# Conditioning phase: the four modulation slabs get a PSUM bank each, and their matmuls, row copies and loads move to earlier places on the tensor, scalar and sync engines

A Trainium2 kernel in raw Bass, reviewed for correctness before it was run.

## The reference

~~~python
import math
import jax, jax.numpy as jnp
from jax import lax
import numpy as np
D_MODEL = 1024
BATCH = 1
SEQ = 512
DEPTH = 1
ATTN_HEADS = 16
ATTN_KV_HEADS = 4
ATTN_HEAD_DIM = 64
ATTN_Q_WIDTH = ATTN_HEADS * ATTN_HEAD_DIM
ATTN_KV_WIDTH = ATTN_KV_HEADS * ATTN_HEAD_DIM
WINDOW = 128
ATTN_BLOCK = 128
DN_HEADS = 8
DN_KEY_DIM = 128
DN_VAL_DIM = 128
DN_QK_WIDTH = DN_HEADS * DN_KEY_DIM
DN_V_WIDTH = DN_HEADS * DN_VAL_DIM
DN_CONV = 4
DN_CONV_CH = 2 * DN_QK_WIDTH + DN_V_WIDTH
DN_CHUNK = 64
PEER_HEADS = 8
PEER_N_KEYS = 128
PEER_N_EXPERTS = PEER_N_KEYS * PEER_N_KEYS
PEER_HALF = 128
PEER_QUERY_DIM = 2 * PEER_HALF
PEER_TOPK = 16
PEER_TOKEN_BLOCK = 128
IN_SIZES = (ATTN_Q_WIDTH, ATTN_KV_WIDTH, ATTN_KV_WIDTH,
            DN_QK_WIDTH, DN_QK_WIDTH, DN_V_WIDTH, DN_V_WIDTH, DN_HEADS, DN_HEADS,
            D_MODEL, D_MODEL)
IN_COLS = sum(IN_SIZES)
EPS = 1e-6
NEG = -1e30
kernel_name = 'hybrid_swa_gdn_peer_block'
def rms_norm(x, gain):
    xf = x.astype(jnp.float32)
    y = xf * lax.rsqrt(jnp.mean(xf * xf, axis=-1, keepdims=True) + EPS)
    return (y * gain.astype(jnp.float32)).astype(x.dtype)
def l2_norm(x):
    xf = x.astype(jnp.float32)
    return xf * lax.rsqrt(jnp.sum(xf * xf, axis=-1, keepdims=True) + EPS)
def split_points():
    pts, acc = [], 0
    for s in IN_SIZES[:-1]:
        acc += s
        pts.append(acc)
    return pts
def causal_depthwise_conv(x, w):
    k_len, ch = w.shape
    return lax.conv_general_dilated(
        x, w[:, None, :].astype(x.dtype), window_strides=(1,), padding=[(k_len - 1, 0)],
        dimension_numbers=('NWC', 'WIO', 'NWC'), feature_group_count=ch)
def sliding_window_attention(q, k, v, sinks):
    b, s = q.shape[:2]
    nb = s // ATTN_BLOCK
    grp = ATTN_HEADS // ATTN_KV_HEADS
    qb = q.reshape(b, nb, ATTN_BLOCK, ATTN_KV_HEADS, grp, ATTN_HEAD_DIM)
    def with_prev(t):
        t = t.reshape(b, nb, ATTN_BLOCK, ATTN_KV_HEADS, ATTN_HEAD_DIM)
        prev = jnp.pad(t[:, :-1], ((0, 0), (1, 0), (0, 0), (0, 0), (0, 0)))
        return jnp.concatenate([prev, t], axis=2)
    kk, vv = with_prev(k), with_prev(v)
    scores = jnp.einsum('bnqhgd,bnkhd->bnhgqk', qb, kk).astype(jnp.float32) * (ATTN_HEAD_DIM ** -0.5)
    qi = jnp.arange(ATTN_BLOCK)[:, None]
    kj = jnp.arange(2 * ATTN_BLOCK)[None, :]
    rel = qi + ATTN_BLOCK - kj
    band = (rel >= 0) & (rel < WINDOW)
    blk = jnp.arange(nb)[:, None, None]
    mask = band[None] & ((blk > 0) | (kj >= ATTN_BLOCK)[None])
    scores = jnp.where(mask[None, :, None, None], scores, NEG)
    sink = jnp.broadcast_to(sinks.astype(jnp.float32).reshape(1, 1, ATTN_KV_HEADS, grp, 1, 1),
                            scores.shape[:-1] + (1,))
    probs = jax.nn.softmax(jnp.concatenate([scores, sink], axis=-1), axis=-1)[..., :-1]
    out = jnp.einsum('bnhgqk,bnkhd->bnqhgd', probs.astype(v.dtype), vv)
    return out.reshape(b, s, ATTN_Q_WIDTH)
def gated_delta_rule(q, k, v, g, beta):
    b, s, h, dk = q.shape
    dv = v.shape[-1]
    nc, cl = s // DN_CHUNK, DN_CHUNK
    def chunks(t):
        return t.astype(jnp.float32).reshape(b, nc, cl, h, t.shape[-1]).transpose(0, 3, 1, 2, 4)
    qc = chunks(q) * (dk ** -0.5)
    kc, vc = chunks(k), chunks(v)
    betac = beta.astype(jnp.float32).reshape(b, nc, cl, h).transpose(0, 3, 1, 2)
    gc = jnp.cumsum(g.astype(jnp.float32).reshape(b, nc, cl, h).transpose(0, 3, 1, 2), axis=-1)
    k_beta = kc * betac[..., None]
    v_beta = vc * betac[..., None]
    tril = jnp.tril(jnp.ones((cl, cl), dtype=bool))
    strict = jnp.tril(jnp.ones((cl, cl), dtype=bool), -1)
    diff = gc[..., :, None] - gc[..., None, :]
    decay = jnp.where(tril, jnp.exp(jnp.where(tril, diff, 0.0)), 0.0)
    a_low = jnp.where(strict, jnp.einsum('bhncd,bhnsd->bhncs', k_beta, kc) * decay, 0.0)
    eye = jnp.eye(cl, dtype=jnp.float32)
    t_mat = lax.linalg.triangular_solve(eye + a_low, jnp.broadcast_to(eye, a_low.shape),
                                        left_side=True, lower=True)
    u = jnp.einsum('bhncs,bhnse->bhnce', t_mat, v_beta)
    w = jnp.einsum('bhncs,bhnsd->bhncd', t_mat, k_beta * jnp.exp(gc)[..., None])
    qk = jnp.einsum('bhncd,bhnsd->bhncs', qc, kc) * decay
    def step(state, inp):
        q_i, k_i, u_i, w_i, g_i, qk_i = inp
        v_new = u_i - jnp.einsum('bhcd,bhde->bhce', w_i, state)
        o = (jnp.einsum('bhcd,bhde->bhce', q_i * jnp.exp(g_i)[..., None], state)
             + jnp.einsum('bhcs,bhse->bhce', qk_i, v_new))
        g_last = g_i[..., -1]
        state = (state * jnp.exp(g_last)[..., None, None]
                 + jnp.einsum('bhcd,bhce->bhde', k_i * jnp.exp(g_last[..., None] - g_i)[..., None], v_new))
        return state, o
    xs = tuple(jnp.moveaxis(t, 2, 0) for t in (qc, kc, u, w, gc, qk))
    state0 = jnp.zeros((b, h, dk, dv), jnp.float32)
    _, o = lax.scan(step, state0, xs)
    return o.transpose(1, 0, 3, 2, 4).reshape(b, s, h, dv)
def peer(xn, w_q, sub_keys, u_tab, v_tab):
    b, s, d = xn.shape
    q = (xn @ w_q).reshape(b, s, PEER_HEADS, 2, PEER_HALF)
    scores = jnp.einsum('bshpd,hpkd->bshpk', q, sub_keys).astype(jnp.float32)
    top_s, top_i = lax.top_k(scores, PEER_TOPK)
    cand_s = (top_s[..., 0, :, None] + top_s[..., 1, None, :]).reshape(b, s, PEER_HEADS, PEER_TOPK * PEER_TOPK)
    cand_i = (top_i[..., 0, :, None] * PEER_N_KEYS + top_i[..., 1, None, :]).reshape(b, s, PEER_HEADS, PEER_TOPK * PEER_TOPK)
    best_s, best_pos = lax.top_k(cand_s, PEER_TOPK)
    idx = jnp.take_along_axis(cand_i, best_pos, axis=-1)
    gate = jax.nn.softmax(best_s, axis=-1)
    n_tok = b * s
    nblk = n_tok // PEER_TOKEN_BLOCK
    sel = PEER_HEADS * PEER_TOPK
    xt = xn.reshape(nblk, PEER_TOKEN_BLOCK, d)
    it = idx.reshape(nblk, PEER_TOKEN_BLOCK, sel)
    gt = gate.reshape(nblk, PEER_TOKEN_BLOCK, sel).astype(xn.dtype)
    def block(args):
        xb, ib, gb = args
        ub = jnp.take(u_tab, ib, axis=0)
        vb = jnp.take(v_tab, ib, axis=0)
        hid = jax.nn.gelu(jnp.einsum('td,ted->te', xb, ub), approximate=False)
        return jnp.einsum('te,ted->td', hid * gb, vb)
    return lax.map(block, (xt, it, gt)).reshape(b, s, d)
def setup_inputs(seed: int = 0) -> dict:
    key = jax.random.key(seed)
    ks = jax.random.split(key, 22)
    L, D = DEPTH, D_MODEL
    def nrm(k, shape, scale):
        return jax.random.normal(k, shape, jnp.float32) * scale
    dt = jnp.exp(jax.random.uniform(ks[11], (L, DN_HEADS), jnp.float32,
                                    minval=math.log(1e-3), maxval=math.log(1e-1)))
    return {
        'x': nrm(ks[0], (BATCH, SEQ, D), 1.0),
        'c': nrm(ks[1], (BATCH, D), 1.0),
        'w_ada': nrm(ks[2], (L, D, 6 * D), 0.5 * D ** -0.5),
        'b_ada': nrm(ks[3], (L, 6 * D), 0.02),
        'norm1_gain': 1.0 + nrm(ks[4], (L, D), 0.02),
        'w_in': nrm(ks[5], (L, D, IN_COLS), D ** -0.5),
        'attn_q_norm': 1.0 + nrm(ks[6], (L, ATTN_HEAD_DIM), 0.02),
        'attn_k_norm': 1.0 + nrm(ks[7], (L, ATTN_HEAD_DIM), 0.02),
        'attn_sinks': nrm(ks[8], (L, ATTN_HEADS), 1.0),
        'dn_conv_w': nrm(ks[9], (L, DN_CONV, DN_CONV_CH), DN_CONV ** -0.5),
        'dn_a_log': jnp.log(jax.random.uniform(ks[10], (L, DN_HEADS), jnp.float32, minval=1.0, maxval=16.0)),
        'dn_dt_bias': dt + jnp.log(-jnp.expm1(-dt)),
        'dn_out_norm': 1.0 + nrm(ks[12], (L, DN_VAL_DIM), 0.02),
        'w_attn_branch': nrm(ks[13], (L, ATTN_Q_WIDTH, D), ATTN_Q_WIDTH ** -0.5),
        'w_dn_branch': nrm(ks[14], (L, DN_V_WIDTH, D), DN_V_WIDTH ** -0.5),
        'w_out': nrm(ks[15], (L, D, D), D ** -0.5),
        'norm2_gain': 1.0 + nrm(ks[16], (L, D), 0.02),
        'peer_w_q': nrm(ks[17], (L, D, PEER_HEADS * PEER_QUERY_DIM), D ** -0.5),
        'peer_sub_keys': nrm(ks[18], (L, PEER_HEADS, 2, PEER_N_KEYS, PEER_HALF), PEER_HALF ** -0.5),
        'peer_u': nrm(ks[19], (L, PEER_N_EXPERTS, D), D ** -0.5),
        'peer_v': nrm(ks[20], (L, PEER_N_EXPERTS, D), PEER_HEADS ** -0.5),
    }
def reference(x, c, w_ada, b_ada, norm1_gain, w_in, attn_q_norm, attn_k_norm, attn_sinks,
              dn_conv_w, dn_a_log, dn_dt_bias, dn_out_norm, w_attn_branch, w_dn_branch, w_out,
              norm2_gain, peer_w_q, peer_sub_keys, peer_u, peer_v):
    b, s, _ = x.shape
    for l in range(DEPTH):
        mod = jax.nn.silu(c) @ w_ada[l] + b_ada[l]
        shift1, scale1, gate1, shift2, scale2, gate2 = [m[:, None, :] for m in jnp.split(mod, 6, axis=-1)]
        h = rms_norm(x, norm1_gain[l]) * (1.0 + scale1) + shift1
        proj = h @ w_in[l]
        aq, ak, av, dq, dk, dv, dz, dbeta, dalpha, gate_a, gate_b = jnp.split(proj, split_points(), axis=-1)
        qa = rms_norm(aq.reshape(b, s, ATTN_HEADS, ATTN_HEAD_DIM), attn_q_norm[l])
        ka = rms_norm(ak.reshape(b, s, ATTN_KV_HEADS, ATTN_HEAD_DIM), attn_k_norm[l])
        va = av.reshape(b, s, ATTN_KV_HEADS, ATTN_HEAD_DIM)
        y_a = sliding_window_attention(qa, ka, va, attn_sinks[l]) @ w_attn_branch[l]
        qkv = jax.nn.silu(causal_depthwise_conv(jnp.concatenate([dq, dk, dv], axis=-1), dn_conv_w[l]))
        cq, ck, cv = jnp.split(qkv, [DN_QK_WIDTH, 2 * DN_QK_WIDTH], axis=-1)
        qd = l2_norm(cq.reshape(b, s, DN_HEADS, DN_KEY_DIM))
        kd = l2_norm(ck.reshape(b, s, DN_HEADS, DN_KEY_DIM))
        vd = cv.reshape(b, s, DN_HEADS, DN_VAL_DIM)
        beta = jax.nn.sigmoid(dbeta.astype(jnp.float32))
        g = -jnp.exp(dn_a_log[l].astype(jnp.float32)) * jax.nn.softplus(
            dalpha.astype(jnp.float32) + dn_dt_bias[l].astype(jnp.float32))
        od = gated_delta_rule(qd, kd, vd, g, beta).astype(x.dtype)
        od = rms_norm(od, dn_out_norm[l]) * jax.nn.silu(dz.reshape(b, s, DN_HEADS, DN_VAL_DIM))
        y_b = od.reshape(b, s, DN_V_WIDTH) @ w_dn_branch[l]
        mix = (jax.nn.sigmoid(gate_a) * y_a + jax.nn.sigmoid(gate_b) * y_b) @ w_out[l]
        x = x + gate1 * mix
        h2 = rms_norm(x, norm2_gain[l]) * (1.0 + scale2) + shift2
        x = x + gate2 * peer(h2, peer_w_q[l], peer_sub_keys[l], peer_u[l], peer_v[l])
    return x
_drawn_inputs = setup_inputs
def setup_inputs(seed=0):
    import zlib
    import numpy as np
    out = dict(_drawn_inputs(seed))
    spreads = {}
    factors = {'b_ada': 3.849,
     'norm1_gain': 8.0,
     'attn_q_norm': 8.0,
     'attn_k_norm': 8.0,
     'attn_sinks': 64.0,
     'dn_a_log': 4.375,
     'dn_out_norm': 23.546,
     'norm2_gain': 48.871}
    for name, (base, spread) in spreads.items():
        noise = np.random.default_rng([zlib.crc32(name.encode()), seed]).standard_normal(out[name].shape)
        drawn = base * np.exp(spread * noise) if base else spread * noise
        out[name] = __import__('jax').numpy.asarray(drawn.astype(out[name].dtype))
    for name, factor in factors.items():
        out[name] = (out[name] * factor).astype(out[name].dtype)
    return out
~~~

## The kernel before

This version passed the check below.

Parts that the change does not touch are left out, as marked.

~~~python
from contextlib import ExitStack
import concourse.bass as bass
from concourse import mybir
F32 = mybir.dt.float32
F32R = mybir.dt.float32r
I32 = mybir.dt.int32
BF16 = mybir.dt.bfloat16
U32 = mybir.dt.uint32
ALU = mybir.AluOpType
ACT = mybir.ActivationFunctionType
AX = mybir.AxisListType.X
P = 128
KB = 1024
SEQ = 512
D = 1024
KC = D // P
NT = SEQ // P
QW, KVW = 1024, 256
NH, NKV, HD = 16, 4, 64
DNH, DNK = 8, 128
DNW = DNH * DNK
CHUNK = 64
NCH = SEQ // CHUNK
COL_K = QW
COL_V = QW + KVW
COL_DN = QW + 2 * KVW
COL_Z = COL_DN + 3 * DNW
COL_BA = COL_Z + DNW
COL_GA = COL_BA + 2 * DNH
COL_GB = COL_GA + D
PH, NKEY, TOPK = 8, 128, 16
PAIRS = ((0, 2, 16), (2, 4, 8), (4, 8, 4), (8, 16, 2))
NCAND = sum((a1 - a0) * nb for a0, a1, nb in PAIRS)
PAIR_KEYS = tuple((32 * (n > 0) + 16 * max(n - 1, 0) + nb * i) // nb for n, (a0, a1, nb) in enumerate(PAIRS)
                  for i in range(a1 - a0))
EPS = 1e-6
NEG = -1e30
LOWEST = -3.4e38
TD = SEQ - P
NA = 64
FIRST = 3
EARLY_FILL = 12
ADA_CHUNKS = (3, 7, 4, 6, 5, 0, 1, 2)
V_CHUNKS = (4, 5, 7, 3, 0, 6, 1, 2)
V_TERMS = [(k, x, y) for k in V_CHUNKS for x, y in ((1, 1), (0, 1), (1, 0))] + [(k, 0, 0) for k in V_CHUNKS]
LOG2E = 1.4426950408889634
LN2 = (0.693359375, -2.12194440e-4)
SLAB = 256
SLAB_BLOCKS = SLAB // P
BASE = 16640
class Count:
    def __init__(self, sem):
        self.sem, self.n, self.reg, self.per = sem, 0, None, 0
    def inc(self, ins):
        ins.then_inc(self.sem, 1)
        self.n += 1
        return ins
    def value(self):
        return self.n if self.reg is None else self.reg * self.per + self.n
    def enter(self, reg, per):
        self.reg, self.per, self.n0 = reg, per, self.n
    def leave(self, trips):
        assert self.n == self.n0 + self.per, (self.n - self.n0, self.per)
        self.n, self.reg = self.n0 + self.per * trips, None
def own(eng, count, ins):
    count.inc(ins)
    eng.wait_ge(count.sem, count.value())
class Memory:
    def __init__(self, nc, ctx):
        self.nc, self.ctx = nc, ctx
        self.bank = [ctx.enter_context(nc.psum_tensor(f"bank{i}", [P, 512], F32)) for i in range(8)]
        self.small_at = 0
        self.sems = []
    def at(self, name, shape, off, dt=F32):
        return self.nc.alloc_sbuf_tensor_at(name, shape, dt, offset=BASE + int(off * KB))
    def small(self, name, shape, dt=F32):
        n = 4
        for s in shape[1:]:
            n *= s
        off = self.small_at
        self.small_at += (n + 31) // 32 * 32
        assert self.small_at <= 16 * KB, name
        return self.nc.alloc_sbuf_tensor_at(name, shape, dt, offset=BASE + off)
    def sem(self, name):
        s = self.nc.alloc_semaphore(name)
        self.sems.append(s)
        return s
    def clear(self):
        self.nc.clear_and_free_semaphores(self.sems)
        self.nc.all_engine_barrier()
        self.sems = []
def constants(nc, m):
    m.ident = m.small("ident", [P, P])
    m.ones = m.small("ones", [P, P])
    m.cum = m.small("cum", [P, P])
    m.same = m.small("same", [P, P])
    m.strict = m.small("strict", [P, P])
    m.level = m.small("level", [P, 6, P])
    m.above = m.small("above", [P, P])
    m.amask = m.small("amask", [P, 2, 2 * P])
    m.carry = m.small("carry", [P, 1])
    m.iota = m.small("iota", [P, P])
    m.colA = m.small("colA", [P, 72])
    m.colB = m.small("colB", [P, 99])
    m.mod = m.small("mod", [P, 48])
    m.silu_c = m.small("silu_c", [P, KC])
    m.scaled1 = m.small("scaled1", [P, KC])
    m.scaled2 = m.small("scaled2", [P, KC])
    m.par = m.small("par", [P, 32])
    m.ba = m.small("ba", [P, NT, 16])
def phase_condition(nc, m, a, st):
    x_nat = m.at("x_nat", [P, NT, D], 16)
    xT = m.at("xT0", [P, KC, SEQ], 132)
    wada = [m.at(f"wada{i}", [P, KC, 512], off) for i, off in enumerate((96, 148, 164, 180))]
    ada_row = m.at("ada_row", [1, 4, 512], 196)
    rowsA = m.at("rowsA", [72, P], 114)
    rowsB = m.at("rowsB", [99, P], 114.5)
    par_row = m.at("par_row", [1, 32], 117)
    xi = m.at("xi", [P, P], 115, I32)
    yi = m.at("yi", [P, P], 115.5, I32)
    zi = m.at("zi", [P, P], 116, I32)
    gt = m.at("gt", [P, P], 116.5)
    sq = m.at("sq", [P, 2, SEQ], 118)
    rs = m.at("rs", [P, SEQ], 122)
    mean, newton = m.at("mean", [P, SEQ], 128), m.at("newton", [P, SEQ], 130)
    ht = m.at("ht", [P, 2, SEQ], 124)
    bank = m.bank
    s_small, s_x, s_wada = m.sem("c_small"), m.sem("c_x"), [m.sem(f"c_wada{i}") for i in range(4)]
    s_iota, s_ident = m.sem("c_iota"), m.sem("c_ident")
    s_xt, s_xtc = m.sem("c_xt"), m.sem("c_xtc")
    s_rows, s_cols, s_sc = m.sem("c_rows"), m.sem("c_cols"), m.sem("c_sc")
    s_ada, s_row, s_adac, s_modc = m.sem("c_ada"), m.sem("c_row"), m.sem("c_adac"), m.sem("c_modc")
    s_sq, s_ms, s_sqrt = m.sem("c_sq"), m.sem("c_ms"), m.sem("c_sqrt")
    s_h, s_xst, s_ht = m.sem("c_h"), m.sem("c_xst"), m.sem("c_ht")
    s_msr = m.sem("c_msr")
    s_split = m.sem("c_split")
    N_SMALL = 13
    wada_v = a["w_ada"].rearrange("o (k p) n -> p (o k) n", p=P)
    w_in = a["w_in"].rearrange("o (k p) n -> p (o k) n", p=P)
    ADA_SLABS = 2 * D // 512
    with nc.Block() as block:
        @block.sync
        def _(sp):
            def row(dst, src):
                sp.dma_start(dst, src).then_inc(s_small, 16)
            row(rowsA[0:8, :], a["c"].rearrange("o (r p) -> (o r) p", p=P))
            row(rowsA[8:16, :], a["norm1_gain"].rearrange("o (r p) -> (o r) p", p=P))
            row(rowsA[16:24, :], a["norm2_gain"].rearrange("o (r p) -> (o r) p", p=P))
            row(rowsA[24:72, :], a["b_ada"].rearrange("o (r p) -> (o r) p", p=P))
            row(rowsB[0:96, :], a["dn_conv_w"].rearrange("o j (r p) -> (o j r) p", p=P))
            row(rowsB[96:97, :], a["dn_out_norm"])
            for h in range(2):
                row(rowsB[97:98, 64 * h:64 * h + 64], a["attn_q_norm"])
                row(rowsB[98:99, 64 * h:64 * h + 64], a["attn_k_norm"])
            row(par_row[:, 0:16], a["attn_sinks"])
            row(par_row[:, 16:24], a["dn_a_log"])
            row(par_row[:, 24:32], a["dn_dt_bias"])
            sp.dma_start(wada[0][:], wada_v[:, :, 0:512]).then_inc(s_wada[0], 16)
            sp.dma_start(x_nat[:], a["x"].rearrange("o (t p) d -> p (o t) d", p=P)).then_inc(s_x, 16)
            for u in range(2):
                st.load(sp, 0, u, True, key_pieces(w_in, u))
            sp.dma_start(wada[2][:], wada_v[:, :, 1024:1536]).then_inc(s_wada[2], 16)
            for u in range(2):
                st.load(sp, 1, u, False, [(slice(0, SLAB), w_in[:, :, SLAB * u:SLAB * u + SLAB])])
        @block.gpsimd
        def _(pool):
            nc.gpsimd.memset(m.ident[:], 0.0).then_inc(s_iota, 1)
            nc.gpsimd.memset(m.ones[:], 1.0).then_inc(s_iota, 1)
            nc.gpsimd.memset(m.amask[:], 0.0).then_inc(s_iota, 1)
            nc.gpsimd.iota(xi[:], pattern=[[0, P]], base=0, channel_multiplier=1).then_inc(s_iota, 1)
            nc.gpsimd.iota(yi[:], pattern=[[1, P]], base=0, channel_multiplier=0).then_inc(s_iota, 1)
            pool.wait_ge(s_iota, 5)
            nc.gpsimd.affine_select(out=m.ident[:], in_=m.ident[:], compare_op=ALU.not_equal, fill=1.0, base=0,
                                    pattern=[[-1, P]], channel_multiplier=1).then_inc(s_ident, 1)
            for z in range(2):
                nc.gpsimd.affine_select(out=m.amask[:, z, P:2 * P], in_=m.amask[:, z, P:2 * P], compare_op=ALU.is_ge,
                                        fill=NEG, base=0, pattern=[[-1, P]], channel_multiplier=1).then_inc(s_ident, 1)
            nc.gpsimd.affine_select(out=m.amask[:, 1, 0:P], in_=m.amask[:, 1, 0:P], compare_op=ALU.is_gt,
                                    fill=NEG, base=0, pattern=[[1, P]], channel_multiplier=-1).then_inc(s_ident, 1)
            nc.gpsimd.memset(m.amask[:, 0, 0:P], NEG).then_inc(s_ident, 1)
        @block.tensor
        def _(pe):
            pe.wait_ge(s_ident, 1)
            pe.wait_ge(s_small, 16 * N_SMALL)
            pe.transpose(bank[2][:, 0:72], rowsA[:], m.ident[0:72, 0:72])
            pe.transpose(bank[2][:, 128:227], rowsB[:], m.ident[0:99, 0:99])
            pe.matmul(bank[3][:, 0:32], m.ones[0:1, :], par_row[:], start=True, stop=True).then_inc(s_rows, 1)
            def ada(j):
                pe.wait_ge(s_wada[j], 16)
                if j >= 2:
                    pe.wait_ge(s_row, j - 1)
                for n, k in enumerate(ADA_CHUNKS):
                    last = pe.matmul(bank[4 + j % 2][0:1, :], m.silu_c[:, k:k + 1], wada[j][:, k, :],
                                     start=(n == 0), stop=(n == KC - 1))
                last.then_inc(s_ada, 1)
            def columns(j):
                pe.wait_ge(s_row, j + 1)
                for c in range(4):
                    last = pe.matmul(bank[7][:, 4 * j + c:4 * j + c + 1], ada_row[:, j, P * c:P * c + P], m.ones[0:1, 0:1],
                                     start=True, stop=True)
                last.then_inc(s_adac, 1)
            pe.wait_ge(s_sc, 1)
            ada(0)
            pe.wait_ge(s_x, 16)
            for k in range(KC):
                if k >= 2:
                    pe.wait_ge(s_xtc, k - 1)
                for t in range(NT):
                    last = pe.transpose(bank[k % 2][:, P * t:P * t + P], x_nat[:, t, P * k:P * k + P], m.ident[:])
                last.then_inc(s_xt, 1)
            for k in range(KC):
                pe.wait_ge(s_sq, k + 1)
                last = pe.matmul(bank[6][:], m.ones[:], sq[:, k % 2, :], start=(k == 0), stop=(k == KC - 1))
                last.then_inc(s_ms, 1)
            for j in range(1, ADA_SLABS):
                ada(j)
                columns(j - 1)
            columns(ADA_SLABS - 1)
            pe.wait_ge(st.lo_done, 2)
            for k in range(KC):
                pe.wait_ge(s_split, k + 1)
                for i in range(FIRST):
                    cols = slice(P * (i % 2), P * (i % 2) + P)
                    pe.matmul(bank[i][:], st.hi[i // 2][:, k, cols], m.h_hi[:, k, :], start=(k == 0), stop=False)
                    pe.matmul(bank[i][:], st.hi[i // 2][:, k, cols], m.h_lo[:, k, :], start=False, stop=False)
                    last = pe.matmul(bank[i][:], st.lo[i // 2][:, k, cols], m.h_hi[:, k, :], start=False, stop=(k == KC - 1))
                    if k == KC - 1:
                        last.then_inc(st.ready, 1)
        @block.scalar
        def _(act):
            act.wait_ge(s_small, 16 * N_SMALL)
            for j in (1, 3):
                act.dma_start(wada[j][:], wada_v[:, :, 512 * j:512 * j + 512]).then_inc(s_wada[j], 16)
            act.wait_ge(s_cols, 1)
            nc.scalar.activation(m.silu_c[:], m.colA[:, 0:KC], ACT.Silu).then_inc(s_sc, 1)
            for k in range(KC):
                act.wait_ge(s_xtc, k + 1)
                if k >= 2:
                    act.wait_ge(s_ms, k - 1)
                nc.scalar.activation(sq[:, k % 2, :], xT[:, k, :], ACT.Square).then_inc(s_sq, 1)
            act.dma_start(m.xT_dram, xT[:].rearrange("p k n -> p (k n)")).then_inc(s_xst, 16)
            act.wait_ge(s_msr, 1)
            nc.scalar.activation(rs[:], rs[:], ACT.Sqrt).then_inc(s_sqrt, 1)
            for u in range(2):
                st.split_hi(act, u, u, 64, True)
            for j in range(ADA_SLABS):
                act.wait_ge(s_ada, j + 1)
                nc.scalar.activation(ada_row[:, j, :], bank[4 + j % 2][0:1, :], ACT.Copy).then_inc(s_row, 1)
            act.wait_ge(s_modc, 1)
            for k in range(KC):
                act.wait_ge(s_ht, k + 1)
                nc.scalar.activation(ht[:, k % 2, :], ht[:, k % 2, :], ACT.Identity, scale=m.scaled1[:, k:k + 1],
                                     bias=m.mod[:, k:k + 1]).then_inc(s_h, 1)
            act.wait_ge(s_xst, 16)
        @block.vector
        def _(dve):
            c = Count(m.sem("c_dve"))
            dve.wait_ge(s_iota, 5)
            own(dve, c, nc.vector.tensor_tensor(gt[:], xi[:], yi[:], ALU.is_gt))
            nc.vector.tensor_tensor(m.strict[:], yi[:], xi[:], ALU.is_gt)
            nc.vector.tensor_tensor(m.cum[:], yi[:], xi[:], ALU.is_ge)
            nc.vector.tensor_copy(m.iota[:], yi[:])
            own(dve, c, nc.vector.tensor_tensor(xi[:], xi[:], yi[:], ALU.bitwise_xor))
            for l in range(7):
                own(dve, c, nc.vector.tensor_scalar(zi[:], xi[:], l, None, ALU.logical_shift_right))
                if l < 6:
                    if l == 0:
                        nc.vector.tensor_scalar(m.above[:], zi[:], 1, None, ALU.is_equal)
                    own(dve, c, nc.vector.tensor_scalar(m.level[:, l, :], zi[:], 1, None, ALU.is_equal))
                    own(dve, c, nc.vector.tensor_tensor(m.level[:, l, :], m.level[:, l, :], gt[:], ALU.mult))
                    if l == 0:
                        own(dve, c, nc.vector.tensor_tensor(m.above[:], m.above[:], m.level[:, 0, :], ALU.subtract))
                else:
                    own(dve, c, nc.vector.tensor_scalar(m.same[:], zi[:], 0, None, ALU.is_equal))
                    nc.vector.tensor_tensor(m.strict[:], m.strict[:], m.same[:], ALU.mult)
                    own(dve, c, nc.vector.tensor_tensor(m.cum[:], m.cum[:], m.same[:], ALU.mult))
            dve.wait_ge(s_rows, 1)
            nc.vector.tensor_copy(m.colB[:], bank[2][:, 128:227])
            nc.vector.tensor_copy(m.par[:], bank[3][:, 0:32])
            own(dve, c, nc.vector.tensor_copy(m.colA[:], bank[2][:, 0:72]))
            nc.vector.engine_nop().then_inc(s_cols, 1)
            for k in range(KC):
                dve.wait_ge(s_xt, k + 1)
                nc.vector.tensor_copy(xT[:, k, :], bank[k % 2][:]).then_inc(s_xtc, 1)
            dve.wait_ge(s_ms, KC)
            nc.vector.tensor_scalar(rs[:], bank[6][:], 1.0 / D, EPS, ALU.mult, ALU.add).then_inc(s_msr, 1)
            dve.wait_ge(s_sqrt, 1)
            own(dve, c, nc.vector.reciprocal(rs[:], rs[:]))
            own(dve, c, nc.vector.tensor_scalar(mean[:], bank[6][:], 1.0 / D, EPS, ALU.mult, ALU.add))
            own(dve, c, nc.vector.tensor_tensor(newton[:], rs[:], rs[:], ALU.mult))
            own(dve, c, nc.vector.tensor_tensor(newton[:], newton[:], mean[:], ALU.mult))
            own(dve, c, nc.vector.tensor_scalar(newton[:], newton[:], -0.5, 1.5, ALU.mult, ALU.add))
            own(dve, c, nc.vector.tensor_tensor(rs[:], rs[:], newton[:], ALU.mult))
            for u in range(2):
                st.split_lo(dve, u, u)
            dve.wait_ge(s_adac, ADA_SLABS)
            own(dve, c, nc.vector.tensor_tensor(m.mod[:, 0:16], bank[7][:, 0:16], m.colA[:, 24:40], ALU.add))
            own(dve, c, nc.vector.tensor_scalar(m.scaled1[:], m.mod[:, 8:8 + KC], 1.0, None, ALU.add))
            own(dve, c, nc.vector.tensor_tensor(m.scaled1[:], m.scaled1[:], m.colA[:, 8:8 + KC], ALU.mult))
            nc.vector.engine_nop().then_inc(s_modc, 1)
            for k in range(KC + 1):
                if k < KC:
                    nc.vector.tensor_tensor(ht[:, k % 2, :], xT[:, k, :], rs[:], ALU.mult).then_inc(s_ht, 1)
                if k >= 1:
                    j = k - 1
                    dve.wait_ge(s_h, k)
                    own(dve, c, nc.vector.tensor_copy(m.h_hi[:, j, :], ht[:, j % 2, :]))
                    own(dve, c, nc.vector.tensor_tensor(m.h_lo[:, j, :], ht[:, j % 2, :], m.h_hi[:, j, :].bitcast(F32),
                                                 ALU.subtract))
                    nc.vector.engine_nop().then_inc(s_split, 1)
def key_pieces(w_in, u):
    base = COL_K + 2 * HD * u
    return [(slice(HD * d, HD * d + HD), w_in[:, :, base + HD * (d // 2):base + HD * (d // 2) + HD]) for d in range(4)]
class Stream:
    def __init__(self, m, name, raw_kb, split_kb):
        self.m = m
        self.raw = [m.at(f"{name}_raw{i}", [P, KC, SLAB], raw_kb[i]) for i in range(2)]
        self.hi = [m.at(f"{name}_hi{i}", [P, KC, SLAB], split_kb[i], F32R) for i in range(2)]
        self.lo = [m.at(f"{name}_lo{i}", [P, KC, SLAB], split_kb[i] + 8, F32R) for i in range(2)]
        self.loaded = [m.sem(f"{name}_loaded{i}") for i in range(2)]
        self.hi_done = m.sem(f"{name}_hi_done")
        self.lo_done = m.sem(f"{name}_lo_done")
        self.ready = m.sem(f"{name}_ready")
        self.read = m.sem(f"{name}_read")
    def load(self, sp, pair, u, first, pieces):
        if not first:
            sp.wait_ge(self.lo_done, pair * 2 + (u - 1))
        for dst, src in pieces:
            sp.dma_start(self.raw[u][:, :, dst], src).then_inc(self.loaded[u], 16)
    def split_hi(self, act, u, s, loads, first):
        act.wait_ge(self.loaded[u], loads)
        if not first:
            act.wait_ge(self.ready, s * 2 - 2)
        self.m.nc.scalar.activation(self.hi[u][:], self.raw[u][:], ACT.Copy).then_inc(self.hi_done, 1)
    def split_lo(self, dve, u, s):
        dve.wait_ge(self.hi_done, s + 1)
        self.m.nc.vector.tensor_tensor(self.lo[u][:], self.raw[u][:], self.hi[u][:].bitcast(F32),
                                       ALU.subtract).then_inc(self.lo_done, 1)
    def part(self, pe, s, k, half, x_hi, x_lo, tokens):
        u = s % 2
        o, cols = self.m.bank[SLAB_BLOCKS * u + half][:, tokens], slice(P * half, P * half + P)
        pe.matmul(o, self.hi[u][:, k, cols], x_hi[:, k, tokens], start=(k == 0), stop=False)
        pe.matmul(o, self.hi[u][:, k, cols], x_lo[:, k, tokens], start=False, stop=False)
        return pe.matmul(o, self.lo[u][:, k, cols], x_hi[:, k, tokens], start=False, stop=(k == KC - 1))
    def multiply_chunks(self, pe, s, x_hi, x_lo, done, before, tokens, ready, at=None):
        pe.wait_ge(self.lo_done, s + 1)
        for k in range(KC):
            pe.wait_ge(done, before + k + 1)
            for half in range(SLAB_BLOCKS):
                last = self.part(pe, s, k, half, x_hi, x_lo, tokens)
                if k == KC - 1 and ready is not None:
                    last.then_inc(ready, 1)
            if at is not None and k == at[0]:
                at[1]()
    def multiply_tokens(self, pe, s, x_hi, x_lo, tokens, ready):
        pe.wait_ge(self.lo_done, s + 1)
        for half in range(SLAB_BLOCKS):
            pe.wait_ge(self.read, s * 2 + (half - 3))
            for k in range(KC):
                last = self.part(pe, s, k, half, x_hi, x_lo, tokens)
            if ready is not None:
                last.then_inc(ready, 1)
    def multiply(self, pe, u, s, x_hi, x_lo, first):
        pe.wait_ge(self.lo_done, s + 1)
        for half in range(SLAB_BLOCKS):
            b = SLAB_BLOCKS * u + half
            if not first:
                pe.wait_ge(self.read, s * 2 + (half - 3))
            cols = slice(P * half, P * half + P)
            for k in range(KC):
                pe.matmul(self.m.bank[b][:], self.hi[u][:, k, cols], x_hi[:, k, :], start=(k == 0), stop=False)
                pe.matmul(self.m.bank[b][:], self.hi[u][:, k, cols], x_lo[:, k, :], start=False, stop=False)
                last = pe.matmul(self.m.bank[b][:], self.lo[u][:, k, cols], x_hi[:, k, :], start=False,
                                 stop=(k == KC - 1))
            last.then_inc(self.ready, 1)
def phase_project(nc, m, a, st):
    m.aq = m.at("aq", [P, 8, SEQ], 100)
    kn = m.at("kn", [P, NKV, SEQ + P], 116)
    m.av = m.at("av", [P, NT + 1, KVW], 201.125)
    m.dn = m.at("dn", [P, 24, SEQ], 128)
    m.fl_raw0 = m.at("fl_raw0", [P, KC, P], 96)
    m.fl_hi0, m.fl_lo0 = m.at("fl_hi0", [P, KC, P], 116, F32R), m.at("fl_lo0", [P, KC, P], 120, F32R)
    w = a["w_in"].rearrange("o (k p) n -> p (o k) n", p=P)
    w_ada = a["w_ada"].rearrange("o (k p) n -> p (o k) n", p=P)
    Q, DN, N = 2, 6, 18
    BLOCKS = 2 * (N - DN)
    NV = KVW + 16
    v_raw = m.at("v_raw", [P, KC, NV], 150.5)
    v_hi = m.at("v_hi", [P, KC, NV], 159, F32R)
    v_lo = m.at("v_lo", [P, KC, NV], 167.5, F32R)
    ADA = 4 * D // P
    ada_w = [m.at(f"ada_w{i}", [P, KC, P], 192.125 + 4 * i) for i in range(2)]
    ada_acc = [m.at(f"ada_acc{i}", [P, P], 200.125 + i / 2) for i in range(2)]
    GRP = NH // NKV
    STEPS = NKV * NT
    sq = m.at("at_sq", [P, 2, SEQ], 176)
    krs = m.at("krs", [P, NKV, SEQ], 180)
    sc = [m.at(f"sc{i}", [P, GRP, 2 * P + 1], 176 + 4.0625 * i) for i in range(2)]
    pT = [m.at(f"pT{i}", [P, 2 * GRP, P], 184.125 + 4 * i) for i in range(2)]
    qrs = m.at("qrs", [P, NT, NH], 126)
    kgain = m.at("kgain", [P, 1], 126.25)
    nm = [m.at(f"nm{i}", [P, GRP], 126.625 + i / 32) for i in range(2)]
    es = [m.at(f"es{i}", [P, GRP], 126.75 + i / 32) for i in range(2)]
    ssum = [m.at(f"ssum{i}", [P, GRP], 126.8125 + i / 32) for i in range(2)]
    sm = 13.5
    m.beta, g = m.at("beta", [P, NT, DNH], sm + 20 / 32), m.at("g", [P, NT, DNH], sm + 24 / 32)
    t1, t2, t3 = (m.at(f"dn_t{i}", [P, NT, DNH], sm + 28 / 32 + i / 8) for i in range(3))
    na = m.at("na", [P, DNH], sm + 1.5)
    m.gcn = m.at("gcn", [P, NT, DNH], sm + 1.5 + 1 / 32)
    er, ef = m.at("exp_r", [P, DNH], 127), m.at("exp_f", [P, DNH], 127 + 1 / 32)
    en = m.at("exp_n", [P, DNH], 127 + 2 / 32, I32)
    gT, run = m.at("gT", [DNH, SEQ], 168), m.at("run", [DNH, SEQ], 170)
    keep16 = m.at("keep16", [DNH, SEQ], 172)
    off, keep4 = m.at("off", [DNH, SEQ // 16], 174), m.at("keep4", [DNH, SEQ // 16], 174.25)
    names = ("fill0 fill_hi fill_lo vload vsplit tap conv ada_own ada_acc ada_sum sq ms krs ksqrt qrs qsqrt prep zero score soft exp den prob "
             "turn turned o out sig f0 ex gT gTd gTr gc keep0 keep").split()
    z = {n: m.sem("pj_" + n) for n in names}
    s_ada_w = [m.sem(f"pj_ada_w{i}") for i in range(2)]
    bank = m.bank
    S_BANK, T_BANK, O_BANK = bank[3:5], bank[5:7], bank[7]
    ADA_COL, GCN_COL = 2 * P, 2 * P + 32
    def index(s, half):
        return 2 * s + half + (NT if s >= DN else 0)
    at_score = {(4 * i) // 3 + 2: i for i in range(STEPS)}
    SLOTS = BLOCKS + 2
    silus = {9: 8, 17: 8, 21: 4, 25: 4}
    ada_after = {i: [c] for c, i in enumerate((6, 8, 9, 10, 12, 13, 18, 19, 20))}
    ADA_MIXED = len(ada_after)
    ada_mixed = {i: [] for i in range(STEPS)}
    for n in range(ADA - ADA_MIXED):
        ada_mixed[n * STEPS // (ADA - ADA_MIXED)].append(ADA_MIXED + n)
    with nc.Block() as block:
        @block.sync
        def _(sp):
            def slab(s):
                c = SLAB * (s - Q) if s < DN else COL_DN + SLAB * (s - DN)
                st.load(sp, s // 2, s % 2, False, [(slice(0, SLAB), w[:, :, c:c + SLAB])])
            sp.dma_start(v_raw[:, :, 0:KVW], w[:, :, COL_V:COL_V + KVW]).then_inc(z["vload"], 16)
            sp.dma_start(v_raw[:, :, KVW:NV], w[:, :, COL_BA:COL_BA + 16]).then_inc(z["vload"], 16)
            for s in range(4, N):
                slab(s)
            sp.dma_start(m.fl_raw0[:], w[:, :, COL_Z:COL_Z + P]).then_inc(z["fill0"], 16)
            sp.wait_ge(z["fill0"], 16)
        @block.gpsimd
        def _(pool):
            c = Count(z["ada_own"])
            nc.gpsimd.memset(kn[:, :, 0:P], 0.0).then_inc(z["zero"], 1)
            nc.gpsimd.memset(m.av[:, 0, :], 0.0).then_inc(z["zero"], 1)
# ... lines 449 to 453 left out
            for i in range(ADA):
                u = i % 2
                pool.wait_ge(s_ada_w[u], 16 * (i // 2 + 1))
                own(pool, c, nc.gpsimd.tensor_tensor(ada_w[u][:], ada_w[u][:], m.silu_c[:]
                                                     .rearrange("p (k o) -> p k o", o=1)
                                                     .to_broadcast([P, KC, P]), ALU.mult))
# ... lines 460 to 477 left out
        def _(pe):
# ... lines 479 to 500 left out
            def values(t):
                free(12 + t)
                tok = slice(P * t, P * t + P)
                for n, (k, x, y) in enumerate(V_TERMS):
                    last = pe.matmul(bank[(12 + t) % 3][:, 0:NV], (m.h_hi, m.h_lo)[x][:, k, tok], (v_hi, v_lo)[y][:, k, :],
                                     start=(n == 0), stop=(n == len(V_TERMS) - 1))
# ... lines 507 to 845 left out
def phase_delta(nc, m, a, st, first_slabs):
    G = 4
# ... lines 848 to 850 left out
    E = m.at("E", full, 68)
# ... lines 852 to 858 left out
    CH = [slice(CHUNK * c, CHUNK * c + CHUNK) for c in range(2)]
    sq = m.at("dn_sq", [P, 2 * DNH, P], 76)
    S = m.at("states", [P, DNH, DNK], 88)
# ... lines 862 to 871 left out
    F_BANK = bank[4:6]
    w_in = a["w_in"].rearrange("o (k p) n -> p (o k) n", p=P)
    FILLS = 2 * DNH - 1
# ... lines 875 to 880 left out
    with nc.Block() as block:
        @block.sync
        def _(sp):
# ... lines 884 to 896 left out
            sp.wait_ge(z["uw"], 2 * NT)
            for i, src in enumerate(first_slabs):
                st.load(sp, 0, i, True, [(slice(0, SLAB), src)])
            keep(FILLS - 1)
            sp.wait_ge(f_sig, 16 * (FILLS - DNH))
        @block.gpsimd
        def _(pool):
# ... lines 904 to 906 left out
            for t in range(NT):
                if t:
                    pool.wait_ge(z["o"], t)
                for h in range(2):
                    hs = slice(G * h, G * h + G)
                    pool.wait_ge(z["E"], t * 2 + (h + 1))
                    if t * 2 + h:
                        pool.wait_ge(z["Es"], t * 4 + 2 * h)
                    for c, rows in enumerate(CH):
                        if c:
                            pool.wait_ge(z["Es"], t * 4 + 2 * h + 1)
# ... lines 918 to 1265 left out
def phase_mix(nc, m, a, st, slabs):
    at, od = m.aq, m.z
    y_hi, y_lo = m.at("y_hi", [P, KC, SEQ], 144, F32R), m.at("y_lo", [P, KC, SEQ], 160, F32R)
    sig_a = [m.at(f"sig_a{i}", [P, 2, SEQ], off) for i, off in enumerate((116, 120, 124, 96))]
    sig_b = [m.at(f"sig_b{i}", [P, 2, SEQ], off) for i, off in enumerate((200, 116, 120, 124))]
    o_sq = m.at("od_sq", [P, 2, SEQ], 192)
    o_rs = m.at("od_rs", [P, 2, SEQ], 196)
# ... lines 1273 to 1277 left out
    TOKENS = (slice(0, SEQ // 2), slice(SEQ // 2, SEQ))
    EARLY = KC // 2
# ... lines 1280 to 1285 left out
    GATES, A, B, OUT, WQ, N = (0, 5, 6, 7), 1, 8, 12, 16, 24
# ... lines 1287 to 1554 left out
def phase_peer(nc, m, a, out):
    NP = 2 * PH
# ... lines 1557 to 1562 left out
    NSEL = 2 * PH * TOPK
    eq = m.at("eq", [P, NSEL, TOPK], 72, BF16)
    fold = [m.at(f"eq_fold{i}", [P, NSEL, 8 >> i], off, BF16) for i, off in enumerate((64, 68, 70))]
    tv, ti, tf = m.at("tv", [P, NP, TOPK], 164), m.at("ti", [P, NP, TOPK], 165, U32), m.at("tf", [P, 2, PH, TOPK], 166, BF16)
    best = [m.at(f"best{i}", [P, PH, TOPK], 167 + i / 2) for i in range(2)]
# ... lines 1568 to 1578 left out
    m.g2row = m.at("g2row", [P, D], 114)
    x2s = [m.at(f"x2_stage{i}", [P, 512], off) for i, off in enumerate((198, 200, 112, 173))]
    TB, GT = 32, 4
    Q = TB // GT
    BATCHES = TD // TB
    A = [m.at(f"hot_i{i}", [P, GT, P], 48 + 2 * i) for i in range(4)]
    B = [m.at(f"hot_j{i}", [P, GT, P], 56 + 2 * i) for i in range(4)]
# ... lines 1586 to 1598 left out
    FILLS = 2 * NT + 4
    STEPS = 10 * NA
    GROUPS = TD // GT
    TAIL = 20
    TURNS = (0, 1)
    SIDE = 400
    SCORES = {82: 2, 184: 3}
    EXPS = {92: 0, 194: 1, 292: 2}
    PICKS = {270: 1, SIDE: 2}
    LATE = 24
# ... lines 1609 to 1612 left out
    GB = 4
    NB = NKEY
    AHEAD = 4
    RING = 4
    u_raw = [m.at(f"u_raw{i}", [P, D], 120 + 4 * i) for i in range(3)]
    v_raw = [m.at(f"vt_raw{i}", [P, D], off) for i, off in enumerate((132, 136, 104, 108))]
    hl = [m.at(f"hl{i}", [P, TD], 176 + 1.5 * i) for i in range(3)]
    x2n = [m.at(f"x2n{i}", [P, D], off) for i, off in enumerate((80, 84, 172, 193))]
    uT_hi = [m.at(f"uT_hi{i}", [P, KC, P], 64 + 8 * i, F32R) for i in range(2)]
    uT_lo = [m.at(f"uT_lo{i}", [P, KC, P], 68 + 8 * i, F32R) for i in range(2)]
# ... lines 1623 to 1631 left out
    acc = m.at("g_acc", [P, D], 198)
    h_raw, h_act, h_w = (m.at(n, [P, PH * TOPK], 112 + i / 2) for i, n in enumerate(("g_hraw", "g_hact", "g_hw")))
    o_nat = [m.at(f"o_nat{i}", [P, D], 140 + 4 * i) for i in range(NT)]
    names = "ut uhi ulo h gelu vhi vlo wt whi wlo yp oe dot act gw add".split()
# ... lines 1636 to 1649 left out
    SLOTS = PH * TOPK
    known = [n % 2 == 0 and n < 2 * NA for n in range(NB)]
    fused = [n for n in range(NB) if not known[n]]
    NF = len(fused)
    at = [fused.index(n) if not known[n] else n // 2 for n in range(NB)]
    with nc.Block() as block:
# ... lines 1656 to 1762 left out
        def _(pe):
# ... lines 1764 to 1885 left out
            def mixed(n):
# ... lines 1887 to 1892 left out
                for t in range(NT - 1):
                    tok = slice(P * t, P * t + P)
                    for i, (w, v) in enumerate(((w_hi, v_hi), (w_hi, v_lo), (w_lo, v_hi))):
                        for q in range(2):
                            ins = pe.matmul(y_bank[t][q][:], w[n % 2][:, tok], v[n % 2][:, 512 * q:512 * q + 512],
# ... lines 1898 to 2027 left out
        def _(dve):
# ... lines 2029 to 2044 left out
            def tile(t):
# ... lines 2046 to 2086 left out
                src = eq
                for i, dst in enumerate(fold):
                    w = 8 >> i
                    own(dve, c, v.tensor_tensor(dst[:], src[:, :, 0:w], src[:, :, w:2 * w], ALU.add))
# ... lines 2091 to 2200 left out
def kernel_program(nc, a, out):
    with ExitStack() as ctx:
        m = Memory(nc, ctx)
        constants(nc, m)
        m.xT_dram = nc.dram_tensor("xT_keep", [P, KC * SEQ], F32, kind="Internal").ap()
# ... lines 2206 to 2211 left out
        m.sig_dram = nc.dram_tensor("sig_keep", [DNH, P, SEQ], F32, kind="Internal").ap()
# ... lines 2213 to 2216 left out
        m.g_dram = nc.dram_tensor("gates", [NKEY // 4, P, TD, 4], F32, kind="Internal").ap()
        m.x2_dram = nc.dram_tensor("x2_keep", [SEQ, D], F32, kind="Internal").ap()
        m.hid_dram = nc.dram_tensor("hid_keep", [NA, P, TD], F32, kind="Internal").ap()
        phase_peer(nc, m, a, out)
_INS = ['x', 'c', 'w_ada', 'b_ada', 'norm1_gain', 'w_in', 'attn_q_norm', 'attn_k_norm', 'attn_sinks', 'dn_conv_w',
        'dn_a_log', 'dn_dt_bias', 'dn_out_norm', 'w_attn_branch', 'w_dn_branch', 'w_out', 'norm2_gain', 'peer_w_q',
        'peer_sub_keys', 'peer_u', 'peer_v']
def kernel(**inputs):
# ... lines 2225 to 2230 left out
    for name in _INS:
        a = _np.ascontiguousarray(inputs[name])
        arrays[f"in_{name}_dram"] = a
        args[name] = nc.dram_tensor(f"in_{name}_dram", a.shape, _mybir.dt.from_np(a.dtype), kind="ExternalInput").ap()
    out = nc.dram_tensor("out_0_dram", (1, SEQ, D), _mybir.dt.from_np(_np.dtype("float32")), kind="ExternalOutput").ap()
# ... lines 2236 to 2239 left out
~~~

## The change

The change takes the modulation product `silu(c) @ w_ada` off the critical path of the conditioning phase. Each of the four 512-column slabs gets its own PSUM bank, so `ada` itself no longer waits for a row copy before a later slab. Slab 1 is interleaved chunk by chunk with the mean-square matmuls, which otherwise wait on the scalar engine's squares. The copies of rows 0 and 1 move forward on the scalar queue, and the third weight slab is loaded before the key slabs.

~~~diff
--- before.py
+++ after.py
@@ -124,8 +124,9 @@
     rs = m.at("rs", [P, SEQ], 122)
     mean, newton = m.at("mean", [P, SEQ], 128), m.at("newton", [P, SEQ], 130)
     ht = m.at("ht", [P, 2, SEQ], 124)
     bank = m.bank
+    ada_bank = [bank[b] for b in (4, 5, 2, 3)]
     s_small, s_x, s_wada = m.sem("c_small"), m.sem("c_x"), [m.sem(f"c_wada{i}") for i in range(4)]
     s_iota, s_ident = m.sem("c_iota"), m.sem("c_ident")
     s_xt, s_xtc = m.sem("c_xt"), m.sem("c_xtc")
     s_rows, s_cols, s_sc = m.sem("c_rows"), m.sem("c_cols"), m.sem("c_sc")
@@ -156,11 +157,11 @@
             row(par_row[:, 16:24], a["dn_a_log"])
             row(par_row[:, 24:32], a["dn_dt_bias"])
             sp.dma_start(wada[0][:], wada_v[:, :, 0:512]).then_inc(s_wada[0], 16)
             sp.dma_start(x_nat[:], a["x"].rearrange("o (t p) d -> p (o t) d", p=P)).then_inc(s_x, 16)
+            sp.dma_start(wada[2][:], wada_v[:, :, 1024:1536]).then_inc(s_wada[2], 16)
             for u in range(2):
                 st.load(sp, 0, u, True, key_pieces(w_in, u))
-            sp.dma_start(wada[2][:], wada_v[:, :, 1024:1536]).then_inc(s_wada[2], 16)
             for u in range(2):
                 st.load(sp, 1, u, False, [(slice(0, SLAB), w_in[:, :, SLAB * u:SLAB * u + SLAB])])
         @block.gpsimd
         def _(pool):
@@ -184,16 +185,18 @@
             pe.wait_ge(s_small, 16 * N_SMALL)
             pe.transpose(bank[2][:, 0:72], rowsA[:], m.ident[0:72, 0:72])
             pe.transpose(bank[2][:, 128:227], rowsB[:], m.ident[0:99, 0:99])
             pe.matmul(bank[3][:, 0:32], m.ones[0:1, :], par_row[:], start=True, stop=True).then_inc(s_rows, 1)
+            def ada_chunk(j, n):
+                k = ADA_CHUNKS[n]
+                ins = pe.matmul(ada_bank[j][0:1, :], m.silu_c[:, k:k + 1], wada[j][:, k, :],
+                                start=(n == 0), stop=(n == KC - 1))
+                if n == KC - 1:
+                    ins.then_inc(s_ada, 1)
             def ada(j):
                 pe.wait_ge(s_wada[j], 16)
-                if j >= 2:
-                    pe.wait_ge(s_row, j - 1)
-                for n, k in enumerate(ADA_CHUNKS):
-                    last = pe.matmul(bank[4 + j % 2][0:1, :], m.silu_c[:, k:k + 1], wada[j][:, k, :],
-                                     start=(n == 0), stop=(n == KC - 1))
-                last.then_inc(s_ada, 1)
+                for n in range(KC):
+                    ada_chunk(j, n)
             def columns(j):
                 pe.wait_ge(s_row, j + 1)
                 for c in range(4):
                     last = pe.matmul(bank[7][:, 4 * j + c:4 * j + c + 1], ada_row[:, j, P * c:P * c + P], m.ones[0:1, 0:1],
@@ -207,13 +210,16 @@
                     pe.wait_ge(s_xtc, k - 1)
                 for t in range(NT):
                     last = pe.transpose(bank[k % 2][:, P * t:P * t + P], x_nat[:, t, P * k:P * k + P], m.ident[:])
                 last.then_inc(s_xt, 1)
+            pe.wait_ge(s_wada[1], 16)
             for k in range(KC):
                 pe.wait_ge(s_sq, k + 1)
                 last = pe.matmul(bank[6][:], m.ones[:], sq[:, k % 2, :], start=(k == 0), stop=(k == KC - 1))
                 last.then_inc(s_ms, 1)
-            for j in range(1, ADA_SLABS):
+                ada_chunk(1, k)
+            columns(0)
+            for j in range(2, ADA_SLABS):
                 ada(j)
                 columns(j - 1)
             columns(ADA_SLABS - 1)
             pe.wait_ge(st.lo_done, 2)
@@ -232,21 +238,25 @@
             for j in (1, 3):
                 act.dma_start(wada[j][:], wada_v[:, :, 512 * j:512 * j + 512]).then_inc(s_wada[j], 16)
             act.wait_ge(s_cols, 1)
             nc.scalar.activation(m.silu_c[:], m.colA[:, 0:KC], ACT.Silu).then_inc(s_sc, 1)
+            def row(j):
+                act.wait_ge(s_ada, j + 1)
+                nc.scalar.activation(ada_row[:, j, :], ada_bank[j][0:1, :], ACT.Copy).then_inc(s_row, 1)
+            row(0)
             for k in range(KC):
                 act.wait_ge(s_xtc, k + 1)
                 if k >= 2:
                     act.wait_ge(s_ms, k - 1)
                 nc.scalar.activation(sq[:, k % 2, :], xT[:, k, :], ACT.Square).then_inc(s_sq, 1)
             act.dma_start(m.xT_dram, xT[:].rearrange("p k n -> p (k n)")).then_inc(s_xst, 16)
             act.wait_ge(s_msr, 1)
             nc.scalar.activation(rs[:], rs[:], ACT.Sqrt).then_inc(s_sqrt, 1)
+            row(1)
             for u in range(2):
                 st.split_hi(act, u, u, 64, True)
-            for j in range(ADA_SLABS):
-                act.wait_ge(s_ada, j + 1)
-                nc.scalar.activation(ada_row[:, j, :], bank[4 + j % 2][0:1, :], ACT.Copy).then_inc(s_row, 1)
+            for j in range(2, ADA_SLABS):
+                row(j)
             act.wait_ge(s_modc, 1)
             for k in range(KC):
                 act.wait_ge(s_ht, k + 1)
                 nc.scalar.activation(ht[:, k % 2, :], ht[:, k % 2, :], ACT.Identity, scale=m.scaled1[:, k:k + 1],
~~~

## The check

The check is the build for the chip, then a run in the instruction-level simulator with its race detector on. The run must end, and the outputs must be finite and agree with the reference within bounds. The ways it can end:

A. it passes
B. a data race: two accesses to the same memory (SBUF, PSUM or DRAM) that nothing orders, a PSUM bank conflict among them
C. a semaphore race: a wait that different increments can meet, or an increment or clear that is not ordered with a wait and can change what the wait sees
D. deadlock or hang: instructions wait on each other for ever, whether the build finds the cycle, the simulator stops, or the run times out
E. NaN or inf turns up in an output or on the way
F. wrong values: finite, but they differ from the reference by more than the check allows
G. a read of memory that was never written or still holds another tile's data, or an access out of bounds
H. the build refuses the kernel: no space, an operand or instruction that the hardware rules do not allow, or a check of the builder such as low-precision accumulation
I. the chip stops the program with an error

## The review, before the run

**PSUM banks 2 and 3.** These deserve the least trust, because `ada_bank = [bank[b] for b in (4, 5, 2, 3)]` reuses banks that already hold other data and `pe.wait_ge(s_row, j - 1)` is gone.

- The first writers are the `rowsA`/`rowsB` transposes into bank 2 and the `par_row` matmul into bank 3. VectorE reads them into `colB`, `par` and `colA`. `colA` comes last and is waited on through `own`, then `engine_nop` raises `s_cols`.
- ScalarE waits for `s_cols` before Silu raises `s_sc`, and TensorE waits for `s_sc` before `ada(0)`. All VectorE reads of banks 2 and 3 therefore precede `ada(2)` and `ada(3)`.
- `colB` and `par` have no increment of their own and rely on VectorE's in-order queue. The `colB` read of bank 2 relied on it before too.
- The later writer of bank 2 is the `FIRST = 3` projection, where `i = 2` writes `bank[2]` with `start=(k == 0)`. TensorE passes `columns(2)` (`s_row >= 3`) and `columns(3)` (`s_row >= 4`) first, so row 2's read of bank 2 is finished.
- Bank 3 has no later writer in this phase, and row 3's read is also covered by `s_row >= 4`.

**Removed wait.** It guarded banks 4 and 5 against reuse by slabs 2 and 3, as did the `s_row` waits of `columns(0)` and `columns(1)` before those slabs. Now each of banks 4 and 5 gets one slab, so nothing there needs guarding.

**Interleaved accumulation.** The mean-square group in bank 6 and slab 1's group in bank 5 are open together. As the Trainium skill's PSUM page states, a starting matmul clears written-bits only in its own bank and quadrants, so neither group disturbs the other. Each has one start (k = 0) and one stop (k = 7).

**Counts.**
- `s_ada` is raised once per slab in order 0, 1, 2, 3, each time at `n == KC - 1`. `row(j)` waits for `j + 1`.
- `s_row` is raised in the same order, and `columns(j)` waits for `j + 1`.
- `s_adac` still reaches 4, which VectorE expects.
- `s_ms` still reaches 8, and each `s_wada[j]` gets one DMA of 16.

**Deadlock trace.**
- ScalarE's `row(0)` waits for `ada(0)`, which needs `s_sc` (raised by the preceding Silu) and `wada[0]`. It does not need the squares.
- TensorE's transposes need only `x_nat` and VectorE's `s_xtc`.
- In the mean-square loop, TensorE waits for `s_sq >= k + 1`. ScalarE's square k needs `s_ms >= k - 1`, which TensorE raised two trips earlier. The added `ada_chunk(1, k)` waits for nothing.
- `pe.wait_ge(s_wada[1], 16)` is met by a DMA that ScalarE issued before Silu.
- `row(1)` follows Sqrt, which needs `s_msr`, which needs `s_ms >= 8`. Slab 1's last chunk comes right after that increment and depends on nothing in ScalarE.
- `columns(1)` needs `row(1)`, and `columns(2)` and `columns(3)` need rows 2 and 3 after `split_hi`. `split_hi` waits only for loads. VectorE's `split_lo` precedes its `s_adac` wait, and TensorE asks for `lo_done` only after `columns(3)`. There is no cycle.

**SBUF.**
- `ada_row` at 196–204 KB is not overlapped by the phase's visible tiles (`wada[3]` ends at 196), and each slab has its own row. Writing it earlier is safe.
- `wada[2]` at 164–180 KB has no earlier user in the visible allocations. No wait lay between its old place and its new place on the sync queue, because the pair-0 loads pass `first=True`.
- The `sq` double buffer keeps its `s_ms` guard.

**Bank collisions.** Row 0 reads bank 4 while TensorE writes banks 0 and 1, then 6 and 5. Row 1 reads bank 5 while TensorE writes banks 7 and 2. Row 2 reads bank 2 while TensorE writes banks 3 and 7. None of these shares a bank.

**Numerics and shapes.** `ADA_CHUNKS` order is kept for every slab, so the sums are the same. Each group writes all 512 columns of partition 0, which the row copy reads. The two `row` helpers live in different engine functions and do not collide.

Chances: A 94%, B 2%, C 0.5%, D 1%, E 0.5%, F 1%, G 0.5%, H 0.5%, I 0%.

Forecast: A.

## The result

The version passed the check. It also gave the right result on a Trainium2 chip.

## Which parts matter

Each of these was run through the same check:

- the change without its part at lines 160 to 162 (from `for u in range(2):`) of the kernel before: passed the check
- the change without its part at lines 236 to 248 (from `for k in range(KC):`) of the kernel before: gave wrong values ("output 0 (1, 512, 1024): relative error 8.698e-01 (under 2e-2 is asked for); farthest at (0, 250, 403): 101.98533630371094 for -197.01498413085938")

## Why

The riskiest place is the reuse of banks 2 and 3 after `pe.wait_ge(s_row, j - 1)` was deleted. Old slabs 2 and 3 went back into banks 4 and 5, so that wait, like the `s_row` wait of the `columns` call just before it, kept them off a row not yet copied. With `ada_bank = [bank[b] for b in (4, 5, 2, 3)]` no slab shares a bank with another, and the wait has nothing left to protect.

What banks 2 and 3 held before is protected by a longer chain. VectorE copies `colB`, `par` and `colA` out of them in that order. `own` on the `colA` copy precedes the `engine_nop` that raises `s_cols`. ScalarE waits for `s_cols` before Silu raises `s_sc`, and TensorE waits for `s_sc` before `ada(0)`. `ada(2)` and `ada(3)` come later still on TensorE.

At the far end, the projection's block `i = 2` writes bank 2. `columns(3)` stands before it and waits for `s_row >= 4`, so row 2 has been copied. The passing run with the race detector agrees.

The second place is the agreement between the bank the tensor engine writes and the bank the scalar engine reads. The run without lines 236 to 248 decides this. There the old `bank[4 + j % 2][0:1, :]` stays in the copy loop while TensorE uses the new list:

- `s_ada` still reaches 3 and 4, so no wait fails.
- For j = 2 the copy reads bank 4, which still holds slab 0. For j = 3 it reads bank 5, which still holds slab 1.
- Slabs 0 and 1 are `shift1` (columns 0 to 1023). Slabs 2 and 3 are `scale1` (1024 to 2047).
- `m.mod[:, 8:16]` then holds shift products plus the scale bias, so `scaled1` is wrong in all eight chunks.

The reads are ordered and finite, and the run reported only wrong values, with relative error 8.698e-01.

The third place is the interleaving of slab 1 with the mean-square group. The two groups are open together, in bank 5 and bank 6. The Trainium skill's PSUM page says a starting matmul clears written-bits over its own bank and the quadrants it writes. Separate banks therefore keep both sums whole. On a chip, had both groups shared a bank, both outputs would have covered the same 512 words of partition 0: the second start would have overwritten the mean-square partial sum there, and the later matmuls of both groups would have added into the same words (not run).

The fourth place is where the early copies sit. `row(0)` waits only for `ada(0)`, which precedes the `x_nat` transposes. `row(1)` stands after Sqrt. By then TensorE has raised `s_ms` to 8, and it issues slab 1's last chunk next without another wait.

Suppose `row(1)` stood before the square loop on ScalarE. It would wait for `s_ada >= 2`, raised at the end of TensorE's interleaved loop. That loop's first trip waits for `s_sq >= 1`, raised by a square behind `row(1)`. Both would stop (not run).

The load move does not matter for correctness. Leaving it out passed, and no wait lies between its two places because both first loads use `first=True`.

The evidence does not isolate the early placement of `row(0)` and `row(1)`, since the left-out part joins it with the bank change. No run shows how much time is saved.

## On a chip

The printed result says the version also gave the right output on a Trainium2 chip, so the values are not left open for that run. The Trainium skill's PSUM page says engines meeting in one bank and quadrant raise an error on the chip; in this phase the code keeps them in different banks or behind semaphores. Nothing shown gives the speed.

## The review in hindsight

The forecast was right. The deciding step was following banks 2 and 3 from `colB`, `par` and `colA` through `s_cols`, Silu and `s_sc` to `ada(2)` and `ada(3)`, and then on to the projection through `s_row >= 4`. The deadlock trace also held: it noted that `row(1)` follows Sqrt and that slab 1's last chunk "depends on nothing in ScalarE".

One small gap remains. Under bank collisions the review lists which bank the copies of rows 0 to 2 read ("Row 2 reads bank 2 while TensorE writes banks 3 and 7"), but uses the list only for collisions. It says that the row copy reads the columns each group writes, but not that the bank read must be the bank the slab was written to. The run with lines 236 to 248 left out, read with the code, shows that this agreement is needed for right numbers, and that the semaphore counts alone would not expose a mismatch. Both sides use `ada_bank[j]`, so the review's conclusion stands.

## What to carry to other kernels

When accumulators move to other banks, check three things: the last reader of what the new bank held, the first later writer of it, and that producer and consumer name the same bank for every index. The left-out run shows that a stale bank expression on the reading side can meet every wait and still give wrong values. Before dropping a wait, check that the reuse it guarded is gone and that no other access relied on it. When two accumulation groups that each have their own start are interleaved, confirm that they lie in different banks or different quadrants.
